# Transformer block with mLSTM, latent and ALiBi attention, Fourier mixing, MLP

A Trainium2 kernel in raw Bass, and a series of changes to it. Each change is traced through the code, then its result is given.

The kernel takes 256 tokens of width 2048 through an mLSTM branch, a latent-attention branch, sigmoid gating, a second mixer with ALiBi attention and a Fourier part, and an MLP in four slabs. Weights stream through a ring of four slots in pieces of two k-tiles, and each `project` on the tensor engine sums high and low parts of both operands into one of two alternating pairs of PSUM banks. The scalar and vector engines drain those banks and free them by raising `proj_read`, while `w_used` reports each piece the tensor engine has finished. Activations are transposed through two transpose banks, from which the scalar engine takes the high part and the vector engine the low part. Order between engines comes from semaphores compared with `Tally` counts or plain numbers; `gated` counts gate tiles that the vector engine has finished.

## The inputs

The reference program's inputs, by name, type and shape:

~~~text
x: float32 [1, 256, 2048]
positions: int32 [1, 256]
norm_g: float32 [1, 2048]
w_in: float32 [1, 2048, 15440]
gate_bias: float32 [1, 16]
conv_w: float32 [1, 4, 2048]
mlstm_norm_g: float32 [1, 2048]
w_a: float32 [1, 2048, 2048]
q_lat_g: float32 [1, 512]
kv_lat_g: float32 [1, 512]
w_uq: float32 [1, 512, 3072]
w_ukv: float32 [1, 512, 4096]
q_norm_g: float32 [1, 192]
k_norm_g: float32 [1, 192]
w_b: float32 [1, 2048, 2048]
w_out: float32 [1, 2048, 2048]
norm_mix_g_2: float32 [1, 2048]
w_in_2: float32 [1, 2048, 4096]
w_fourier_2: float32 [1, 4, 256, 256]
w_out_2: float32 [1, 2048, 2048]
norm_mlp_g_2: float32 [1, 2048]
w_up_2: float32 [1, 2048, 8192]
w_down_2: float32 [1, 8192, 2048]
norm_final_g_2: float32 [2048]
~~~

## The kernel

This version passes the check below. Parts that the changes do not touch are left out, as marked.

~~~python
import concourse.bass as bass
from concourse import mybir
from contextlib import ExitStack, contextmanager
import numpy as np
P = 128
TOK, TT = 256, 2
D = 2048
KT = D // P
CW = 512
H_A, DK_A, DV_A = 8, 128, 256
H_B, D_NOPE, D_ROPE, D_HQK = 16, 128, 64, 192
H_2, HD_2 = 8, 128
LORA = 512
FG, FD = 4, 256
N_SLABS = 4
EPS = 1e-6
BIG = 1e30
PIECE = 2 * CW
RING = 4
NORM_FULL = 8
NORM_LORA = 2
UNITS = 1 + 4 * (4 + 4 + 8 + 4 + 2 + 8) + 14 + 4 * (4 + 4 + 4) + 4 * 8 + 4 * 4 + 4 * N_SLABS * 8
CONSTS = {}
PARAMS = {}
def _columns(table, names):
    at = 0
    for name, n in names:
        table[name] = slice(at, at + n)
        at += n
    return at
N_CONSTS = _columns(CONSTS, [("ident", 128), ("attn_mask", 384), ("ml_mask", 256)])
EARLY = {}
N_EARLY = _columns(EARLY, [("tri", 128), ("ones", 128), ("inv_freq", 32)])
N_PARAMS = _columns(PARAMS, [("norm_g", 16), ("ml_g", 16), ("q_lat_g", 4), ("kv_lat_g", 4), ("q_nope_g", 1),
# ... lines 35 to 37 left out
    def __init__(self):
        self.n, self.reg, self.step = 0, None, 0
    def add(self, k=1):
        self.n += k
    def at(self, ahead=0):
        v = self.n + ahead
        return v if self.reg is None else self.reg * self.step + v
    def cycle(self, period):
        v = self.n // period + 1
        return v if self.reg is None else self.reg * (self.step // period) + v
@contextmanager
def loop(eng, count, steps):
    with eng.Fori(0, count) as i:
        first = {t: t.n for t in steps}
        for t, k in steps.items():
            t.reg, t.step = i, k
        yield i
    for t, k in steps.items():
        assert t.n == first[t] + k, (t.n - first[t], k)
        t.n, t.reg = first[t] + count * k, None
def build(nc, stream, x_in, consts_in, early_in, params_in, pos_in, dft_in, alibi_in, fg_in, wf_in, z_store, ga_store, gb_store,
          out):
    f32, f32r, i32 = mybir.dt.float32, mybir.dt.float32r, mybir.dt.int32
    ALU, ACT, AX = mybir.AluOpType, mybir.ActivationFunctionType, mybir.AxisListType
    MUL, ADD, SUB, MAX, MIN = ALU.mult, ALU.add, ALU.subtract, ALU.max, ALU.min
    ctx = ExitStack()
    with ctx:
        base = 16512
        K = 1024
        def place(name, shape, dt, kb):
            return nc.alloc_sbuf_tensor_at(name, shape, dt, offset=base + int(kb * K))
# ... lines 69 to 164 left out
        def psum(name, shape=(P, 512)):
            return ctx.enter_context(nc.psum_tensor(name, list(shape), f32))
# ... lines 167 to 171 left out
        def par_c(name, i=0):
            s = PARAMS[name]
            return par[:, s.start + i:s.start + i + 1]
        def sem(name):
            return ctx.enter_context(nc.semaphore(name))
# ... lines 177 to 238 left out
        uf_ready = sem("uf_ready")
        f_g = sem("f_g")
        f_ge = sem("f_ge")
        f_r = sem("f_r")
        f_re = sem("f_re")
        f_y = sem("f_y")
        f_hi = sem("f_hi")
        f_lo = sem("f_lo")
        relu = sem("relu")
        fg_in_s = sem("fg_in_s")
        out_ready = sem("out_ready")
        stored = sem("stored")
        def wait(eng, s, value):
            if not isinstance(value, int) or value > 0:
                eng.wait_ge(s, value)
        x_v = x_in.rearrange("(t p) d -> p t d", p=P)
        out_v = out.rearrange("(t p) d -> p t d", p=P)
        block = ctx.enter_context(nc.Block())
        PIECES = 2 * UNITS
        @block.sync
        def _(sp):
            sp.dma_start(cst[:, :], consts_in).then_inc(cst_ready, 16)
            sp.dma_start(early[:, :], early_in).then_inc(early_ready, 16)
            sp.dma_start(nat[:, :, :], x_v).then_inc(x_ready, 16)
            for u in range(RING):
# ... lines 264 to 278 left out
        def _(pool):
            pool.dma_start(pos_i[:, :], pos_in).then_inc(pos_ready, 16)
            pool.dma_start(par[:, :], params_in).then_inc(par_ready, 16)
            nc.gpsimd.memset(neg_half[:, :], -0.5).then_inc(pool_init, 1)
            nc.gpsimd.memset(v_a[:, :, :, DV_A:DV_A + 1], 1.0).then_inc(pool_init, 1)
            nc.gpsimd.memset(mrow[:, :, 0:P], 0.0).then_inc(pool_init, 1)
            pool.wait_ge(pool_init, 1)
            asked = Tally()
            def power(dst, src, width):
                asked.add()
                pool.wait_ge(pow_asked, asked.at())
                nc.gpsimd.tensor_tensor(dst, src, neg_half[:, 0:width], ALU.pow).then_inc(pow_done, 1)
            flat = lambda ap: ap.rearrange("p a b -> p (a b)")
            power(inv1[:, :], ms1[:, :], TT)
            pool.wait_ge(z_full, 1)
            pool.dma_start(z_store, z1[:, :, :]).then_inc(z_out, 16)
            power(flat(inv_l[:, :, :]), flat(ms_l[:, :, :]), 2 * TT)
            for h in range(4):
                power(ml_f[:, :], ml_ms[:, :], TT)
            pool.wait_ge(z_full, 2)
            pool.dma_start(ga_store, z2[:, :, :]).then_inc(z_out, 16)
            for h in range(4, H_A):
                power(ml_f[:, :], ml_ms[:, :], TT)
            pool.wait_ge(z_full, 3)
            pool.dma_start(gb_store, z1[:, :, :]).then_inc(z_out, 16)
            power(flat(inv_q[:, :, :]), flat(ss_q[:, :, :]), TT * H_B)
            for i in range(4):
                power(flat(inv_k[:, :, :]), flat(ss_k[:, :, :]), TT * 4)
            pool.wait_ge(w_used, RING + 2 * (1 + 4 * 30 + 14))
            pool.dma_start(yb[:, :, :], z_store).then_inc(yb_in, 16)
            pool.wait_ge(s_done, H_B)
            pool.dma_start(ga[:, :, :], ga_store).then_inc(g_in[0], 16)
            pool.dma_start(gb[:, :, :], gb_store).then_inc(g_in[1], 16)
            pool.wait_ge(w_used, RING + 2 * (1 + 4 * 30 + 14 + 4 * 8) + 1)
            pool.dma_start(yb[:, :, :], x_v).then_inc(x_again, 16)
            pool.wait_ge(gated, 8 + 4 + 8)
            pool.dma_start(alibi[:, :, :], alibi_in).then_inc(alibi_in_s, 16)
            pool.dma_start(dft[:, :, :], dft_in).then_inc(dft_in_s, 16)
            pool.dma_start(wf[:, :, :, :], wf_in).then_inc(dft_in_s, 16)
            power(inv2[:, :], ms1[:, :], TT)
            power(inv3[:, :], ms1[:, :], TT)
            pool.wait_ge(s_done, H_B + H_2)
            pool.dma_start(fg[:, :], fg_in).then_inc(fg_in_s, 16)
            power(inv4[:, :], ms1[:, :], TT)
        @block.tensor
        def _(pe):
            piece, chunk, tr = Tally(), Tally(), Tally()
            by_act, by_dve = Tally(), Tally()
            used = {by_act: t_by_act, by_dve: t_by_dve}
            readers = []
            def group(src, by, n=4):
                if len(readers) > 1:
                    pe.wait_ge(used[readers[-2]], readers[-2].at(-1 if readers[-1] is readers[-2] else 0))
                readers.append(by)
                by.add()
# ... lines 334 to 337 left out
            def from_nat(buf, g):
                return lambda b: buf[:, b % 2, (2 * g + b // 2) * P:(2 * g + b // 2 + 1) * P]
            def project(hi, lo, k0=0, pieces=NORM_FULL, slot=None, before=None):
                banks = [proj[2 * (chunk.n % 2) + t] for t in range(TT)]
                wait(pe, proj_read, (chunk.at(-1) if chunk.reg is None else chunk.at(-1)) * 2)
                for j in range(pieces):
                    if before:
                        before(j)
                    pe.wait_ge(w_rest, piece.at(1))
                    s = piece.n % RING
                    for k in range(2):
                        kt = k0 + 2 * j + k
                        wh, wl = w_hi[:, s, k * CW:(k + 1) * CW], w_lo[:, s, k * CW:(k + 1) * CW]
                        for t in range(TT):
                            ah, al = hi[:, kt, t * P:(t + 1) * P], lo[:, kt, t * P:(t + 1) * P]
                            first, end = j == 0 and k == 0, j == pieces - 1 and k == 1
                            nc.tensor.matmul(banks[t][:, :], ah, wh, start=first, stop=False)
                            nc.tensor.matmul(banks[t][:, :], ah, wl, start=False, stop=False)
                            last = nc.tensor.matmul(banks[t][:, :], al, wh, start=False, stop=end)
                    last.then_inc(w_used, 1)
                    piece.add()
                    if slot:
                        slot(j)
                chunk.add()
            def jit(buf, n0=0, n=8):
                g0 = by_dve.n - n0
                for g in range(n0, n0 + 2):
                    group(from_nat(buf, g - n0), by_dve)
                def slot(j):
                    if n0 + 2 <= j + 2 < n0 + n:
                        group(from_nat(buf, j + 2 - n0), by_dve)
                    elif n0 and j + 2 < n0 + 2:
                        pass
                def before(j):
                    if n0 <= j < n0 + n:
                        pe.wait_ge(t_by_dve, g0 + j + 1)
                return slot, before
# ... lines 375 to 413 left out
            def stg_slot(j, n, by=by_dve, more=None):
                if j == 0:
                    pe.wait_ge(staged, n)
                if j < 2:
                    group(from_nat(stg, j), by)
                if more:
                    more(j)
# ... lines 421 to 431 left out
            def mlstm_slot(h):
                def slot(j):
                    if h == 0:
                        stg_slot(j, 6)
                    if j == 1:
                        if h == 0:
                            pe.wait_ge(qk_ready, 8)
                            pe.wait_ge(m_row, 1)
                        wait(pe, ml_done, h)
                        q, k = qk_t[:, h, :], qk_t[:, H_A + h, :]
                        nc.tensor.matmul(bank_a[:, 0:TOK], k[:, 0:P], q, start=True, stop=True)
# ... lines 443 to 445 left out
                    if j == 3:
# ... lines 447 to 453 left out
                        nc.tensor.matmul(bank_a[:, 0:DV_A + 1], pt[:, 2 * P:3 * P], v_a[:, 1, h, :], start=False,
                                         stop=True).then_inc(ml_o, 1)
                return slot
            for h in range(H_A):
                project(a_hi, a_lo, slot=mlstm_slot(h))
            def q_slot(j, n, buf):
                if j == 0:
                    pe.wait_ge(staged, n)
                group(from_nat(buf, j), by_act)
# ... lines 463 to 468 left out
            def k_slot(i):
                def slot(j):
                    if j == 1:
                        pe.wait_ge(k_scaled, i)
                        group(from_nat(stg, 0), by_act)
                        group(from_nat(stg, 1), by_act)
                        group(from_nat(stg2, 0), by_act)
                return slot
# ... lines 477 to 480 left out
            def scores_b(h):
                wait(pe, s_read, h)
                r = slice(64 * (h % 2), 64 * (h % 2) + 64)
                for t, keys, to in ((0, P, 0), (1, TOK, P)):
# ... lines 485 to 489 left out
            def probs_b(h):
                pe.wait_ge(p_ready, h + 1)
                group(lambda b: stg[:, h % 2, b * P:(b + 1) * P], by_act, n=3)
                return by_act.n
            def values_b(h, n):
                pe.wait_ge(t_by_act, n)
                wait(pe, o_read, h)
                pt = stg2[:, h % 2, 0:384]
                v0, v1 = v_b[:, 0, h * P:(h + 1) * P], v_b[:, 1, h * P:(h + 1) * P]
# ... lines 499 to 503 left out
            for c in range(4):
                def slot(j, c=c):
# ... lines 506 to 508 left out
                    if second:
                        t_of[h] = probs_b(h)
                    else:
                        if h == 0:
                            pe.wait_ge(proj_read, 2 * 45)
                        scores_b(h)
                        if h:
                            values_b(h - 1, t_of[h - 1])
                project(a_hi, a_lo, slot=slot, before=ya_before if c == 0 else None)
            values_b(H_B - 1, t_of[H_B - 1])
            pe.wait_ge(o_read, H_B)
            yb_slot, yb_before = jit(yb)
            project(a_hi, a_lo, slot=yb_slot, before=yb_before)
            for c in range(3):
                project(a_hi, a_lo)
            pe.wait_ge(gated, 8 + 4 + 2)
            y_slot, y_before = jit(nat)
            def y_slot_all(j):
                if j == 2:
                    pe.wait_ge(gated, 8 + 4 + 8)
                y_slot(j)
            project(a_hi, a_lo, slot=y_slot_all, before=y_before)
            for c in range(3):
                project(a_hi, a_lo)
            pe.wait_ge(res_ready, 2)
            r_slot, r_before = jit(nat)
            def r_slot_all(j):
                if j == 2:
                    pe.wait_ge(res_ready, 8)
                r_slot(j)
            project(a_hi, a_lo, slot=r_slot_all, before=r_before)
            for i in range(4):
                project(a_hi, a_lo, slot=lambda j: stg_slot(j, 13 + i, by_act))
            project(a_hi, a_lo)
            def scores_2(h):
                wait(pe, s_read, H_B + h)
                if h == 0:
                    pe.wait_ge(t_by_act, by_act.n)
# ... lines 547 to 550 left out
            def probs_2(h):
                pe.wait_ge(p_ready, H_B + h + 1)
                group(lambda b: stg[:, h % 2, b * P:(b + 1) * P], by_act)
                return by_act.n
            def values_2(h, n):
                pe.wait_ge(t_by_act, n)
                wait(pe, o_read, H_B + h)
                pt = stg2[:, h % 2, :]
                for t in range(TT):
# ... lines 560 to 577 left out
            def positions_dft(g):
                wait(pe, f_ge, 2 * (g - 1))
                for ct in range(2):
                    for kt in range(2):
# ... lines 582 to 585 left out
            def channels_dft(g):
                pe.wait_ge(f_ge, 2 * g + 2)
                wait(pe, f_re, g)
                if g == 0:
                    pe.wait_ge(s_read, H_B + H_2)
# ... lines 591 to 596 left out
            def fourier_map(g):
                pe.wait_ge(f_re, g + 1)
                wait(pe, f_lo, g)
                if g == 0:
                    pe.wait_ge(o_read, H_B + H_2)
# ... lines 602 to 618 left out
            def mix_before(j):
                if j < 4:
                    pe.wait_ge(f_lo, j + 1)
                else:
                    pe.wait_ge(t_by_dve, g0 + j - 3)
            def mix_slot(j):
                if j < 2:
                    group(from_nat(y2, j + 2), by_dve)
# ... lines 627 to 634 left out
            with loop(pe, N_SLABS, {piece: 64, chunk: 8, tr: 8, by_dve: 8, up: 4}):
                def hidden_slot(j):
                    if j == 0:
                        pe.wait_ge(relu, up.at() * 2)
                    if j < 2:
                        group(from_nat(stg, j), by_dve)
# ... lines 641 to 645 left out
                def hidden_before(j):
                    if j == 0:
                        pe.wait_ge(t_by_dve, by_dve.at())
                    if j == 6:
                        pe.wait_ge(t_by_dve, by_dve.at())
# ... lines 651 to 655 left out
        def _(act):
            piece, done, chunk, tr, seq = Tally(), Tally(), Tally(), Tally(), Tally()
            sums = Tally()
            A = nc.scalar.activation
            def chain(ins):
                ins.then_inc(act_seq, 1)
                seq.add()
                act.wait_ge(act_seq, seq.at())
            def split(n=1):
                for _ in range(n):
# ... lines 666 to 674 left out
            def pieces(n=NORM_FULL, slot=None, ahead=True):
                for j in range(n):
                    if ahead:
                        split()
                    if slot:
                        slot(j)
                done.add(n)
            def banks():
                act.wait_ge(w_used, done.at(RING))
                b = [proj[2 * (chunk.n % 2) + t] for t in range(TT)]
                chunk.add()
                return b
            def transposed():
                act.wait_ge(t_done, tr.at(1))
                b = tbank[tr.n % 2]
                tr.add()
                return b
            def high(dst, kt, g=None, i=0):
                b = transposed()
                if g is None:
                    last = A(dst[:, kt:kt + 2, :].rearrange("p a b -> p (a b)"), b[:, :], ACT.Copy)
                else:
                    for f in range(2):
                        last = A(dst[:, kt + f, :], b[:, f * TOK:(f + 1) * TOK], ACT.Copy, scale=par_c(g, i + f))
                last.then_inc(t_hi, 1)
            def square_sum(junk, src, dst):
                wait(act, sumsq, sums.at())
                A(junk, src, ACT.Square, accum_out=dst).then_inc(sumsq, 1)
                sums.add()
# ... lines 704 to 718 left out
            def exp_slot(j):
                if j == 3:
                    act.wait_ge(m_sum, 1)
                    A(expm[:, :, :], expm[:, :, :], ACT.Exp, scale=-1.0).then_inc(m_exp, 1)
            acc = [stg2[:, j, :] for j in range(2)]
            sgm = [z2[:, 0, j * CW:(j + 1) * CW] for j in range(2)]
            def conv_slot(j):
                if j < 2:
                    tr.add()
                    act.wait_ge(conv_done, tr.at(-8))
                    A(sgm[j], acc[j], ACT.Sigmoid).then_inc(conv_sig, 1)
            def stage(inv, n):
                for t, b in enumerate(banks()):
                    last = A(stg[:, t, :], b[:, :], ACT.Copy, scale=inv[:, t:t + 1])
                    last.then_inc(proj_read, 1)
                act.wait_ge(proj_read, chunk.at() * 2)
                act.sem_inc(staged, 1)
            act.wait_ge(pow_done, 1)
            for i in range(4):
                pieces(slot=exp_slot if i == 0 else conv_slot)
                stage(inv1, i + 1)
            for i in range(4):
                pieces(slot=conv_slot if i == 0 else None)
                for t, b in enumerate(banks()):
                    A(v_a[:, t, 2 * i:2 * i + 2, 0:DV_A], b[:, :].rearrange("p (h d) -> p h d", h=2), ACT.Copy,
                      scale=inv1[:, t:t + 1]).then_inc(proj_read, 1)
            act.wait_ge(proj_read, chunk.at() * 2)
            act.sem_inc(v_ready, 8)
            tiles = Tally()
            with loop(act, 4, {piece: 16, done: 16, chunk: 2, tiles: 2}) as i:
                pieces()
                for t, b in enumerate(banks()):
                    wait(act, gated, tiles.at())
                    A(stg[:, t, :], b[:, :], ACT.Sigmoid, scale=inv1[:, t:t + 1]).then_inc(proj_read, 1)
                pieces()
                for t, b in enumerate(banks()):
                    A(stg2[:, t, :], b[:, :], ACT.Sigmoid, scale=inv1[:, t:t + 1]).then_inc(sig, 1)
                tiles.add(2)
            with loop(act, 2, {piece: 16, done: 16, chunk: 2, tiles: 4}) as i:
                for c in range(2):
                    pieces()
                    for t, b in enumerate(banks()):
                        act.wait_ge(gated, tiles.at())
                        A(stg[:, t, :], b[:, :], ACT.Sigmoid, scale=inv1[:, t:t + 1]).then_inc(sig, 1)
                    tiles.add(2)
            act.wait_ge(gated, tiles.at())
            for i in range(2):
                def lat_slot(j, i=i):
                    if i and j < 2:
                        high(lat_hi, 2 * j, "q_lat_g", 2 * j)
                pieces(slot=lat_slot)
                stage(inv1, 5 + i)
                for t in range(TT):
                    square_sum(stg2[:, t, :], stg[:, t, :], ss_l[:, i, t:t + 1])
            for h in range(H_A):
                def slot(j, h=h):
                    if h == 0 and j < 2:
                        high(lat_hi, 4 + 2 * j, "kv_lat_g", 2 * j)
# ... lines 777 to 779 left out
                    if j == 3:
                        act.wait_ge(ml_o, h + 1)
                        for t, b in enumerate((bank_b, bank_a)):
                            A(stg[:, t, 0:DV_A], b[:, 0:DV_A], ACT.Square, accum_out=ml_ss[:, t:t + 1]).then_inc(ml_q, 1)
                pieces(slot=slot)
                dst = z2 if h < 4 else z1
# ... lines 786 to 794 left out
            def out_group(dst, scale=None):
                b = transposed()
                src = b[:, :]
                if scale is None:
                    A(dst.rearrange("p a b -> p (a b)"), src, ACT.Copy).then_inc(t_by_act, 1)
                else:
                    A(dst.rearrange("p a b -> p (a b)"), src, ACT.Copy, scale=scale).then_inc(t_by_act, 1)
            act.wait_ge(pow_done, 2)
            act.wait_ge(ml_done, H_A)
            for i in range(4):
                pieces(NORM_LORA, slot=(lambda j: out_group(qn_t[:, 4 * (i - 1) + 2 * j:4 * (i - 1) + 2 * j + 2, :],
                                                            par_c("q_nope_g"))) if i else None)
                wait(act, squared, i)
                stage(inv_cq, 7 + i)
            act.wait_ge(z_out, 48)
            for i in range(2):
                pieces(NORM_LORA, slot=(lambda j: out_group(qn_t[:, 12 + 2 * j:14 + 2 * j, :], par_c("q_nope_g")))
                       if i == 0 else (lambda j: out_group(qr_t[:, 2 * j:2 * j + 2, :])))
                act.wait_ge(squared if i == 0 else staged, 4 if i == 0 else 11)
                for t, b in enumerate(banks()):
                    A(stg[:, t, :], b[:, :], ACT.Copy, scale=inv_cq[:, t:t + 1]).then_inc(proj_read, 1)
            for i in range(4):
                def slot(j, i=i):
                    if i == 0:
                        out_group(qr_t[:, 4 + 2 * j:6 + 2 * j, :])
                    elif j == 1:
                        k_groups(i - 1)
                def k_groups(i):
                    for f in range(2):
                        out_group(kn_t[:, 4 * i + 2 * f:4 * i + 2 * f + 2, :], par_c("k_nope_g"))
                    out_group(kr_t[:, 2 * i:2 * i + 2, :])
# ... lines 826 to 828 left out
                for t, b in enumerate(banks()):
                    A(stg[:, t, :], b[:, :], ACT.Copy, scale=inv_ckv[:, t:t + 1]).then_inc(proj_read, 1)
            for i in range(4):
                pieces(NORM_LORA, slot=(lambda j: k_groups(3) if j == 1 else None) if i == 0 else None)
# ... lines 833 to 837 left out
            for c in range(4):
                def slot(j, c=c):
# ... lines 840 to 842 left out
                    if second:
                        b = transposed()
                        wait(act, o_done, h - 1)
                        A(stg2[:, h % 2, 0:384], b[:, 0:384], ACT.Copy).then_inc(t_by_act, 1)
                    else:
                        act.wait_ge(b_ready, h + 1)
                        s = stg[:, h % 2, :]
                        A(s[:, 0:P], s[:, 0:P], ACT.Exp, bias=nb[:, h % 2, 0:1], scale=inv_q[:, 0, h:h + 1],
                          accum_out=den[:, h % 2, 0:1])
                        A(s[:, P:384], s[:, P:384], ACT.Exp, bias=nb[:, h % 2, 1:2], scale=inv_q[:, 1, h:h + 1],
                          accum_out=den[:, h % 2, 1:2]).then_inc(p_ready, 1)
                pieces(slot=slot)
                for t, b in enumerate(banks()):
                    A(nat[:, t, c * CW:(c + 1) * CW], b[:, :], ACT.Copy).then_inc(proj_read, 1)
            for g in range(2):
                high(a_hi, 2 * g)
            act.wait_ge(g_in[0], 16)
            act.wait_ge(g_in[1], 16)
            for c in range(4):
                def slot(j, c=c):
                    if c == 0 and j < 6:
                        high(a_hi, 2 * (j + 2))
                    if j == 6:
                        wait(act, gated, 8 + 4 + 2 * c)
                        for t in range(TT):
                            A(stg[:, t, :], ga[:, t, c * CW:(c + 1) * CW], ACT.Sigmoid).then_inc(sig, 1)
                            A(stg2[:, t, :], gb[:, t, c * CW:(c + 1) * CW], ACT.Sigmoid).then_inc(sig, 1)
                pieces(slot=slot)
                chunk.add()
            for g in range(2):
                high(a_hi, 2 * g)
            def res_squares(c, n):
                act.wait_ge(res_ready, n)
                for t in range(TT):
                    square_sum(stg2[:, t, :], nat[:, t, c * CW:(c + 1) * CW], ss2[:, t, c:c + 1])
            for c in range(4):
                def slot(j, c=c):
                    if c == 0 and j < 6:
                        high(a_hi, 2 * (j + 2))
                    if c and j == 0:
                        res_squares(c - 1, 2 * c)
# ... lines 884 to 889 left out
                def slot(j, i=i):
                    if i == 0:
                        if j < 6:
                            high(a_hi, 2 * (j + 2), "mix_g", 2 * (j + 2))
                    elif j < 2:
                        dst = (q2_t, k2_t)[(i - 1) // 2]
                        out_group(dst[:, 4 * ((i - 1) % 2) + 2 * j:4 * ((i - 1) % 2) + 2 * j + 2, :])
# ... lines 897 to 904 left out
            for c in range(2):
                def slot(j, c=c):
                    h, second = divmod(8 * c + j, 2)
                    if second:
                        b = transposed()
                        wait(act, o_done, H_B + h - 1)
                        A(stg2[:, h % 2, :], b[:, :], ACT.Copy).then_inc(t_by_act, 1)
                    else:
# ... lines 913 to 921 left out
            def dft_out(g):
                wait(act, f_r, g - 1)
                for ct in range(2):
                    act.wait_ge(f_g, 2 * g + ct + 1)
                    A(g_sb[:, g % 2, ct, :], proj[2 * (g % 2) + ct][:, :], ACT.Copy, scale=1.0 / FD).then_inc(f_ge, 1)
# ... lines 927 to 936 left out
                def slot(j, c=c):
                    if c == 0 and j < 2:
                        high(a_hi, 12 + 2 * j)
                    if c and j == 3:
                        res_squares(c - 1, 8 + 2 * c)
# ... lines 942 to 951 left out
            def slab(last):
                for c in range(8):
                    def slot(j, c=c):
                        if 1 <= c <= 4 and j < 2:
                            high(m_hi, 4 * (c - 1) + 2 * j)
                    pieces(slot=slot)
                    if c < 4:
                        for t, b in enumerate(banks()):
                            A(stg[:, t, :], b[:, :], ACT.Relu, scale=inv3[:, t:t + 1]).then_inc(proj_read, 1)
                    else:
                        chunk.add()
# ... lines 963 to 969 left out
        def _(dve):
            piece, done, chunk, tr, seq, his = (Tally() for _ in range(6))
            V = nc.vector
            def chain(ins):
                ins.then_inc(dve_seq, 1)
                seq.add()
                dve.wait_ge(dve_seq, seq.at())
            def split(n=1):
                for _ in range(n):
# ... lines 979 to 985 left out
            def pieces(n=NORM_FULL, slot=None):
                for j in range(n):
                    split()
                    if slot:
                        slot(j)
                done.add(n)
            def banks():
                dve.wait_ge(w_used, done.at(RING))
                b = [proj[2 * (chunk.n % 2) + t] for t in range(TT)]
                chunk.add()
                return b
            def low(hi, lo, kt, g=None, i=0):
                his.add()
                dve.wait_ge(t_hi, his.at())
                b = tbank[tr.n % 2]
                tr.add()
                if g is None:
                    last = V.tensor_tensor(lo[:, kt:kt + 2, :].rearrange("p a b -> p (a b)"), b[:, :],
                                           hi[:, kt:kt + 2, :].rearrange("p a b -> p (a b)").bitcast(f32), SUB)
                else:
                    for f in range(2):
                        last = V.scalar_tensor_tensor(lo[:, kt + f, :], b[:, f * TOK:(f + 1) * TOK], par_c(g, i + f),
                                                      hi[:, kt + f, :].bitcast(f32), MUL, SUB)
                last.then_inc(t_by_dve, 1)
            def mean(dst, src, n):
                V.tensor_scalar(dst, src, 1.0 / n, EPS, MUL, ADD).then_inc(pow_asked, 1)
            two_pi = 2 * np.pi
            c1 = 6.28125
            c2 = float(np.float32(np.round((two_pi - c1) * 2 ** 21) / 2 ** 21))
            c3 = float(np.float32(two_pi - c1 - c2))
            magic = 1.5 * 2 ** 23
            pi_f = float(np.nextafter(np.float32(np.pi), np.float32(0)))
            dve.wait_ge(pos_ready, 16)
            dve.wait_ge(cst_ready, 16)
            dve.wait_ge(early_ready, 16)
            chain(V.tensor_copy(pos_f[:, :], pos_i[:, :]))
            for t in range(TT):
                ang, k, r = sin[:, t, :], tmp[:, t, :], cos[:, t, :]
                chain(V.tensor_scalar(ang, early[:, EARLY["inv_freq"]], pos_f[:, t:t + 1], None, MUL))
# ... lines 1025 to 1052 left out
            def rope(dst, src, tmp_s, cs, sn):
                x1, x2 = src[..., 0:32], src[..., 32:64]
                d1, d2 = dst[..., 0:32], dst[..., 32:64]
                V.tensor_tensor(d1, x1, cs, MUL).then_inc(dve_seq, 1)
                seq.add()
                chain(V.tensor_tensor(d2, x2, sn, MUL))
                chain(V.tensor_tensor(d1, d1, d2, SUB))
                V.tensor_tensor(d2, x2, cs, MUL).then_inc(dve_seq, 1)
                seq.add()
                chain(V.tensor_tensor(x1, x1, sn, MUL))
# ... lines 1063 to 1091 left out
            def conv_slot(j, i):
                if j < 2:
# ... lines 1094 to 1096 left out
                    for n in range(4):
                        for f in range(2):
# ... lines 1099 to 1105 left out
                            if n < 3:
                                last.then_inc(dve_seq, 1)
                                seq.add()
                        if n < 3:
                            dve.wait_ge(dve_seq, seq.at())
                    last.then_inc(conv_done, 1)
                    dve.wait_ge(conv_done, 2 * i + j + 1)
# ... lines 1113 to 1123 left out
            for i in range(3):
                pieces()
                chunk.add()
            tiles = Tally()
            with loop(dve, 4, {piece: 16, done: 16, chunk: 2, tiles: 2, seq: 2}) as i:
                pieces()
                chunk.add()
                pieces()
                for t, b in enumerate(banks()):
                    tiles.add()
                    dve.wait_ge(sig, tiles.at())
                    chain(V.tensor_tensor(stg2[:, t, :], stg2[:, t, :], stg[:, t, :], MUL))
                    V.scalar_tensor_tensor(nat[:, t, bass.ds(i * CW, CW)], b[:, :], inv1[:, t:t + 1], stg2[:, t, :], MUL,
                                           MUL).then_inc(gated, 1)
                    dve.wait_ge(gated, tiles.at())
                    dve.sem_inc(proj_read, 1)
            with loop(dve, 2, {piece: 16, done: 16, chunk: 2, tiles: 4}) as i:
                for c in range(2):
                    pieces()
                    for t, b in enumerate(banks()):
                        tiles.add()
                        dve.wait_ge(sig, tiles.at())
                        V.scalar_tensor_tensor(z1[:, t, bass.ds(i * (2 * CW) + c * CW, CW)], b[:, :], inv1[:, t:t + 1],
                                               stg[:, t, :], MUL, MUL).then_inc(gated, 1)
                        dve.wait_ge(gated, tiles.at())
                        dve.sem_inc(proj_read, 1)
            dve.sem_inc(z_full, 1)
            for i in range(2):
                def lat_slot(j, i=i):
                    if i and j < 2:
                        low(lat_hi, lat_lo, 2 * j, "q_lat_g", 2 * j)
                pieces(slot=lat_slot)
                chunk.add()
            mask = cst[:, CONSTS["ml_mask"]]
            for h in range(H_A):
                def slot(j, h=h):
                    if h == 0 and j < 2:
# ... lines 1161 to 1163 left out
                        mean(ms_l[:, :, :], ss_l[:, :, :], LORA)
                    e, pt = stg2[:, 0, 0:384], stg2[:, 1, 0:384]
                    if j == 1:
                        dve.wait_ge(ml_s, h + 1)
                        V.scalar_tensor_tensor(e[:, 0:TOK], bank_b[:, 0:TOK], a_nat[:, 0, h:h + 1], mask, SUB,
                                               MAX).then_inc(ml_e, 1)
                        V.scalar_tensor_tensor(e[:, TOK:384], bank_b[:, P:TOK], a_nat[:, 1, h:h + 1], mask[:, 0:P], SUB,
                                               MAX).then_inc(ml_e, 1)
                    if j == 2:
                        dve.wait_ge(ml_w, h + 1)
                        V.scalar_tensor_tensor(pt, bank_a[:, 0:384], DK_A ** -0.5, e, MUL, MUL).then_inc(ml_p, 1)
                    if j == 3:
                        dve.wait_ge(ml_q, 2 * h + 2)
                        if h == 0:
                            dve.wait_ge(m_exp, 1)
                        for t, b in enumerate((bank_b, bank_a)):
                            V.tensor_scalar(ml_t[:, t:t + 1], b[:, DV_A:DV_A + 1], -1.0, None, MUL).then_inc(dve_seq, 1)
                            seq.add()
                        dve.wait_ge(dve_seq, seq.at())
                        for t, b in enumerate((bank_b, bank_a)):
                            chain(V.scalar_tensor_tensor(ml_r[:, t:t + 1], b[:, DV_A:DV_A + 1], expm[:, t, h:h + 1],
                                                         ml_t[:, t:t + 1], MAX, MAX))
                        chain(V.reciprocal(ml_r[:, :], ml_r[:, :]))
                        chain(V.tensor_tensor(ml_t[:, :], ml_r[:, :], ml_r[:, :], MUL))
                        chain(V.tensor_tensor(ml_t[:, :], ml_t[:, :], ml_ss[:, :], MUL))
                        mean(ml_ms[:, :], ml_t[:, :], DV_A)
                    if j == 4:
                        dve.wait_ge(pow_done, 3 + h)
                        chain(V.tensor_tensor(ml_r[:, :], ml_f[:, :], ml_r[:, :], MUL))
                        for t, b in enumerate((bank_b, bank_a)):
                            o = nat[:, t, h * DV_A:(h + 1) * DV_A]
                            last = V.scalar_tensor_tensor(o, b[:, 0:DV_A], ml_r[:, t:t + 1], o, MUL, MUL)
                        last.then_inc(ml_done, 1)
                pieces(slot=slot)
                chunk.add()
            def squares(buf, width, dst):
                for t in range(TT):
                    V.tensor_tensor(stg2[:, t, :], buf[:, t, :], buf[:, t, :], MUL).then_inc(dve_seq, 1)
                    seq.add()
                for t in range(TT):
                    dve.wait_ge(dve_seq, seq.at(t - 1) if t == 0 else seq.at(-1))
                    if t:
                        dve.sem_inc(squared, 1)
                    last = V.tensor_reduce(dst(t), stg2[:, t, :].rearrange("p (h d) -> p h d", d=width), AX.X, ADD)
                    last.then_inc(dve_seq, 1)
                    seq.add()
                dve.wait_ge(dve_seq, seq.at())
            for i in range(4):
                def slot(j, i=i):
                    if i:
                        tr.add()
                pieces(NORM_LORA, slot=slot)
                chunk.add()
                dve.wait_ge(proj_read, chunk.at() * 2)
                squares(stg, D_NOPE, lambda t: ss_q[:, t, 4 * i:4 * i + 4])
            for i in range(2):
                pieces(NORM_LORA)
# ... lines 1221 to 1271 left out
            for c in range(4):
                def slot(j, c=c):
# ... lines 1274 to 1284 left out
                    dve.wait_ge(s_read, h + 1)
                    V.tensor_reduce(nmax[:, h % 2, 0:1], s[:, 0:P], AX.X, MAX, negate=True).then_inc(dve_seq, 1)
                    seq.add()
                    chain(V.tensor_reduce(nmax[:, h % 2, 1:2], s[:, P:384], AX.X, MAX, negate=True))
# ... lines 1289 to 1300 left out
            for c in range(4):
                def slot(j, c=c):
                    if c == 0 and j < 6:
                        low(a_hi, a_lo, 2 * (j + 2))
                    if j == 7:
                        for t in range(TT):
                            y = nat[:, t, c * CW:(c + 1) * CW]
                            dve.wait_ge(sig, 8 + 8 + 4 * c + 2 * t + 2)
                            V.tensor_tensor(y, y, stg[:, t, :], MUL).then_inc(dve_seq, 1)
                            seq.add()
                pieces(slot=slot)
                for t, b in enumerate(banks()):
                    y = nat[:, t, c * CW:(c + 1) * CW]
                    V.tensor_tensor(stg2[:, t, :], b[:, :], stg2[:, t, :], MUL).then_inc(proj_read, 1)
                    dve.wait_ge(proj_read, chunk.at(-1) * 2 + t + 1)
                    dve.wait_ge(dve_seq, seq.at())
                    V.tensor_tensor(y, y, stg2[:, t, :], ADD).then_inc(gated, 1)
            def add_chunk(c, other):
                for t, b in enumerate(banks()):
                    o = nat[:, t, c * CW:(c + 1) * CW]
                    V.tensor_tensor(o, b[:, :], other[:, t, c * CW:(c + 1) * CW], ADD).then_inc(res_ready, 1)
                    res.add()
                    dve.wait_ge(res_ready, res.at())
                    dve.sem_inc(proj_read, 1)
# ... lines 1325 to 1332 left out
            def mean_of_chunks(n):
                dve.wait_ge(sumsq, n)
                chain(V.tensor_reduce(ss1[:, :], ss2[:, :, :], AX.X, ADD))
                mean(ms1[:, :], ss1[:, :], D)
# ... lines 1337 to 1339 left out
            def in2_slot(j):
                if j < 6:
                    low(a_hi, a_lo, 2 * (j + 2), "mix_g", 2 * (j + 2))
# ... lines 1343 to 1371 left out
            for g in range(FG):
                dve.wait_ge(f_r, g + 1)
                wait(dve, f_y, g)
                V.tensor_copy(re_sb[:, :, :].rearrange("p a b -> p (a b)"), bank_a[:, :]).then_inc(f_re, 1)
                dve.wait_ge(f_hi, g + 1)
# ... lines 1377 to 1380 left out
            for c in range(4):
                pieces(slot=(lambda j: low(a_hi, a_lo, 12 + 2 * j) if j < 2 else None) if c == 0 else None)
                add_chunk(c, nat)
            for g in range(8):
                low(a_hi, a_lo, 2 * g, "mlp_g", 2 * g)
            mean_of_chunks(14 + 8)
            hid = Tally()
            def slab():
                for c in range(8):
                    def slot(j, c=c):
                        if 1 <= c <= 4 and j < 2:
                            low(m_hi, m_lo, 4 * (c - 1) + 2 * j)
                    pieces(slot=slot)
                    if c < 4:
                        chunk.add()
                        for t in range(TT):
                            dve.wait_ge(proj_read, chunk.at(-1) * 2 + t + 1)
                            V.tensor_tensor(stg[:, t, :], stg[:, t, :], stg[:, t, :], MUL).then_inc(relu, 1)
                    else:
                        add_chunk(c - 4, nat)
            with loop(dve, N_SLABS - 1, {piece: 64, done: 64, chunk: 8, tr: 8, his: 8, res: 8}):
                slab()
            slab()
            dve.wait_ge(sumsq, 22 + 2)
            mean(ms1[:, :], ss1[:, :], D)
            dve.wait_ge(fg_in_s, 16)
            dve.wait_ge(pow_done, 18)
            for t in range(TT):
                V.scalar_tensor_tensor(nat[:, t, :], nat[:, t, :], inv4[:, t:t + 1], fg[:, :], MUL, MUL).then_inc(out_ready, 1)
def _units(w):
    k, n = w.shape
    v = w.reshape(k // 512, 4, P, n // CW, CW).transpose(3, 0, 2, 1, 4)
    return v.reshape(-1, P, 4 * CW)
# ... lines 1414 to 1476 left out
def kernel(**inputs):
# ... lines 1478 to 1495 left out
    ap = {n: nc.dram_tensor(n, a.shape, mybir.dt.from_np(a.dtype), kind="ExternalInput").ap() for n, a in arrays.items()}
    stores = [nc.dram_tensor(n, (P, TT, D), f32, kind="Internal").ap() for n in ("z_store", "ga_store", "gb_store")]
    out = nc.dram_tensor("out", (TOK, D), f32, kind="ExternalOutput").ap()
# ... lines 1499 to 1502 left out
~~~

## The check

Each version is built for the chip and then run in the instruction-level simulator with its race detector on. The run must end, and the outputs must be finite and agree with the reference within bounds. A version can fail by a data race (a PSUM bank conflict among them), a semaphore race, a deadlock, NaN or inf, wrong values, a read of memory that it has not written, or a refusal by the build. The simulator fills memory that was never written with NaN and refuses most reads of bytes that still belong to an earlier tile.

## Change 1, to the kernel above

~~~diff
--- before.py
+++ after.py
@@ -248,6 +248,7 @@
         fg_in_s = sem("fg_in_s")
         out_ready = sem("out_ready")
         stored = sem("stored")
+        GATED_IN = 2 + 8 + 8
         def wait(eng, s, value):
             if not isinstance(value, int) or value > 0:
                 eng.wait_ge(s, value)
@@ -311,7 +312,7 @@
             pool.dma_start(gb[:, :, :], gb_store).then_inc(g_in[1], 16)
             pool.wait_ge(w_used, RING + 2 * (1 + 4 * 30 + 14 + 4 * 8) + 1)
             pool.dma_start(yb[:, :, :], x_v).then_inc(x_again, 16)
-            pool.wait_ge(gated, 8 + 4 + 8)
+            pool.wait_ge(gated, GATED_IN + 8)
             pool.dma_start(alibi[:, :, :], alibi_in).then_inc(alibi_in_s, 16)
             pool.dma_start(dft[:, :, :], dft_in).then_inc(dft_in_s, 16)
             pool.dma_start(wf[:, :, :, :], wf_in).then_inc(dft_in_s, 16)
@@ -521,11 +522,11 @@
             project(a_hi, a_lo, slot=yb_slot, before=yb_before)
             for c in range(3):
                 project(a_hi, a_lo)
-            pe.wait_ge(gated, 8 + 4 + 2)
+            pe.wait_ge(gated, GATED_IN + 2)
             y_slot, y_before = jit(nat)
             def y_slot_all(j):
                 if j == 2:
-                    pe.wait_ge(gated, 8 + 4 + 8)
+                    pe.wait_ge(gated, GATED_IN + 8)
                 y_slot(j)
             project(a_hi, a_lo, slot=y_slot_all, before=y_before)
             for c in range(3):
@@ -748,7 +749,7 @@
             with loop(act, 4, {piece: 16, done: 16, chunk: 2, tiles: 2}) as i:
                 pieces()
                 for t, b in enumerate(banks()):
-                    wait(act, gated, tiles.at())
+                    act.wait_ge(gated, tiles.at(2))
                     A(stg[:, t, :], b[:, :], ACT.Sigmoid, scale=inv1[:, t:t + 1]).then_inc(proj_read, 1)
                 pieces()
                 for t, b in enumerate(banks()):
@@ -758,10 +759,10 @@
                 for c in range(2):
                     pieces()
                     for t, b in enumerate(banks()):
-                        act.wait_ge(gated, tiles.at())
+                        act.wait_ge(gated, tiles.at(2))
                         A(stg[:, t, :], b[:, :], ACT.Sigmoid, scale=inv1[:, t:t + 1]).then_inc(sig, 1)
                     tiles.add(2)
-            act.wait_ge(gated, tiles.at())
+            act.wait_ge(gated, tiles.at(2))
             for i in range(2):
                 def lat_slot(j, i=i):
                     if i and j < 2:
@@ -863,7 +864,7 @@
                     if c == 0 and j < 6:
                         high(a_hi, 2 * (j + 2))
                     if j == 6:
-                        wait(act, gated, 8 + 4 + 2 * c)
+                        act.wait_ge(gated, GATED_IN + 2 * c)
                         for t in range(TT):
                             A(stg[:, t, :], ga[:, t, c * CW:(c + 1) * CW], ACT.Sigmoid).then_inc(sig, 1)
                             A(stg2[:, t, :], gb[:, t, c * CW:(c + 1) * CW], ACT.Sigmoid).then_inc(sig, 1)
@@ -1009,6 +1010,7 @@
                 last.then_inc(t_by_dve, 1)
             def mean(dst, src, n):
                 V.tensor_scalar(dst, src, 1.0 / n, EPS, MUL, ADD).then_inc(pow_asked, 1)
+            dve.sem_inc(gated, 2)
             two_pi = 2 * np.pi
             c1 = 6.28125
             c2 = float(np.float32(np.round((two_pi - c1) * 2 ** 21) / 2 ** 21))
@@ -1135,7 +1137,7 @@
                     chain(V.tensor_tensor(stg2[:, t, :], stg2[:, t, :], stg[:, t, :], MUL))
                     V.scalar_tensor_tensor(nat[:, t, bass.ds(i * CW, CW)], b[:, :], inv1[:, t:t + 1], stg2[:, t, :], MUL,
                                            MUL).then_inc(gated, 1)
-                    dve.wait_ge(gated, tiles.at())
+                    dve.wait_ge(gated, tiles.at(2))
                     dve.sem_inc(proj_read, 1)
             with loop(dve, 2, {piece: 16, done: 16, chunk: 2, tiles: 4}) as i:
                 for c in range(2):
@@ -1145,7 +1147,7 @@
                         dve.wait_ge(sig, tiles.at())
                         V.scalar_tensor_tensor(z1[:, t, bass.ds(i * (2 * CW) + c * CW, CW)], b[:, :], inv1[:, t:t + 1],
                                                stg[:, t, :], MUL, MUL).then_inc(gated, 1)
-                        dve.wait_ge(gated, tiles.at())
+                        dve.wait_ge(gated, tiles.at(2))
                         dve.sem_inc(proj_read, 1)
             dve.sem_inc(z_full, 1)
             for i in range(2):
~~~

The change has the vector engine add 2 to `gated` at the start, raises the printed waits on `gated` to match, and counts 2 + 8 + 8 instead of 8 + 4 in the later ones. Two things are to be checked: whether `gated` really reaches every count built on `GATED_IN`, and whether each `tiles.at(2)` wait names exactly the tiles that its `tiles.at()` wait named.

`dve.sem_inc(gated, 2)` stands before the vector engine's first computation and waits for nothing. The loop of 4 then adds 2 per trip, 8 in all, and the loop of 2 adds 4 per trip, another 8. The count is then 18, which is `GATED_IN`. The later `for c in range(4)` loop adds 2 per chunk and ends at 26, which is `GATED_IN + 8`. The scalar engine's `GATED_IN + 2 * c` asks only for chunks before `c`. The tensor engine asks for 20 and 26 behind the four projections those chunks need, and Pool asks for 26 behind its loads of `ga` and `gb`. No wait stands in front of its own supplier.

`tiles` counts tiles alone. In the first scalar loop `tiles.at(2)` is 2i + 2, the early 2 plus 2i tiles; in the second it is 2 plus 8 + 4i + 2c tiles; after it, 18 covers all sixteen. On the vector engine `tiles.add()` comes first, so tile k asks for k + 2, reached only when tile k completes. `sig` has no early counts and keeps `tiles.at()`.

Verdict: it passes the check.

Result: the version passed the check.

## Change 2, on top of change 1

~~~diff
--- before.py
+++ after.py
@@ -312,7 +312,7 @@
             pool.dma_start(gb[:, :, :], gb_store).then_inc(g_in[1], 16)
             pool.wait_ge(w_used, RING + 2 * (1 + 4 * 30 + 14 + 4 * 8) + 1)
             pool.dma_start(yb[:, :, :], x_v).then_inc(x_again, 16)
-            pool.wait_ge(gated, GATED_IN + 8)
+            pool.wait_ge(gated, 8 + 4 + 8)
             pool.dma_start(alibi[:, :, :], alibi_in).then_inc(alibi_in_s, 16)
             pool.dma_start(dft[:, :, :], dft_in).then_inc(dft_in_s, 16)
             pool.dma_start(wf[:, :, :, :], wf_in).then_inc(dft_in_s, 16)
@@ -522,7 +522,7 @@
             project(a_hi, a_lo, slot=yb_slot, before=yb_before)
             for c in range(3):
                 project(a_hi, a_lo)
-            pe.wait_ge(gated, GATED_IN + 2)
+            pe.wait_ge(gated, 8 + 4 + 2)
             y_slot, y_before = jit(nat)
             def y_slot_all(j):
                 if j == 2:
~~~

The change returns two waits on `gated`, Pool's before the `alibi`, `dft` and `wf` loads and the tensor engine's before `jit(nat)`, to 8 + 4 + 8 and 8 + 4 + 2. Two things are to be checked: whether every access to the bytes those loads overwrite is finished before they start, and whether the first chunk of `nat` is final before `jit(nat)` transposes it.

In the version it starts from, `gated` is 18 before the `yb` chunks and 26 after them. Pool's preceding `w_used` wait asks for 335 pieces above `RING`; the 335th is piece 0 of the projection on `nat`. That piece follows `before(0)`, which waits for that projection's first `low`. The `yb` loop issues `low` only under `if c == 0 and j < 6:`, so this one is queued behind all eight `ADD`s and behind the wait for `sig` 32, the last reads of `ga` and `gb`. The Trainium skill's page "PSUM — Partial Sum Buffer" calls the VectorE queue strict FIFO, so this `low` goes through the engine behind the `ADD`s. What 26 would prove is thus already proved, and asking for 20 gives up nothing.

The wait for 14 is below 18 and orders nothing. But `yb` projection c = 3 is chunk 52 and waits for `proj_read` 102, both multiplies of c = 1. Those follow `sig` 22 and 24, raised after `act.wait_ge(gated, GATED_IN + 2 * c)` asked for 20. Columns 0 to 511 are therefore final before `jit(nat)` reads them.

Verdict: it passes the check.

Result: the version passed the check.

## Change 3, to the kernel above

~~~diff
--- before.py
+++ after.py
@@ -1173,7 +1173,7 @@
                         dve.wait_ge(ml_w, h + 1)
                         V.scalar_tensor_tensor(pt, bank_a[:, 0:384], DK_A ** -0.5, e, MUL, MUL).then_inc(ml_p, 1)
                     if j == 3:
-                        dve.wait_ge(ml_q, 2 * h + 2)
+                        dve.wait_ge(ml_o, h + 1)
                         if h == 0:
                             dve.wait_ge(m_exp, 1)
                         for t, b in enumerate((bank_b, bank_a)):
@@ -1185,6 +1185,7 @@
                                                          ml_t[:, t:t + 1], MAX, MAX))
                         chain(V.reciprocal(ml_r[:, :], ml_r[:, :]))
                         chain(V.tensor_tensor(ml_t[:, :], ml_r[:, :], ml_r[:, :], MUL))
+                        dve.wait_ge(ml_q, 2 * h + 2)
                         chain(V.tensor_tensor(ml_t[:, :], ml_t[:, :], ml_ss[:, :], MUL))
                         mean(ml_ms[:, :], ml_t[:, :], DV_A)
                     if j == 4:
@@ -1201,9 +1202,7 @@
                     V.tensor_tensor(stg2[:, t, :], buf[:, t, :], buf[:, t, :], MUL).then_inc(dve_seq, 1)
                     seq.add()
                 for t in range(TT):
-                    dve.wait_ge(dve_seq, seq.at(t - 1) if t == 0 else seq.at(-1))
-                    if t:
-                        dve.sem_inc(squared, 1)
+                    dve.wait_ge(dve_seq, seq.at(t - 1))
                     last = V.tensor_reduce(dst(t), stg2[:, t, :].rearrange("p (h d) -> p h d", d=width), AX.X, ADD)
                     last.then_inc(dve_seq, 1)
                     seq.add()
@@ -1395,7 +1394,7 @@
                         chunk.add()
                         for t in range(TT):
                             dve.wait_ge(proj_read, chunk.at(-1) * 2 + t + 1)
-                            V.tensor_tensor(stg[:, t, :], stg[:, t, :], stg[:, t, :], MUL).then_inc(relu, 1)
+                            V.tensor_tensor(stg[:, t, :], stg[:, t, :], stg[:, t, :], MUL).then_inc(relu, 2)
                     else:
                         add_chunk(c - 4, nat)
             with loop(dve, N_SLABS - 1, {piece: 64, done: 64, chunk: 8, tr: 8, his: 8, res: 8}):
~~~

The change waits on `ml_o` before the denominator reads and on `ml_q` only before `ml_ss`, simplifies the wait in `squares` and drops its `squared` increment, and makes each `relu` increment 2. Two things are to be checked: whether `squared` reaches every count that the scalar engine waits for, and whether `relu` reaching `up.at() * 2` means that both halves of that chunk's `stg` are squared.

The diff removes `dve.sem_inc(squared, 1)`, one count for each `squares` call, while `wait(act, squared, i)` and the wait after it ask for 1 to 4. Those counts are gone, a second fault. `up.at() * 2` asks for two counts a chunk, and `stg[:, 0, :]` alone now supplies two, so it no longer proves both halves: a third. Both stand behind the eight mLSTM heads in program order, so neither is met first.

At head 0, slot 3, the scalar engine passes `act.wait_ge(ml_o, h + 1)` and squares `b[:, 0:DV_A]` of `bank_b`, then of `bank_a`, raising `ml_q`. The vector engine now passes the same `ml_o` count, and `m_exp` comes from an `Exp` issued before those squares. It then reads `b[:, DV_A:DV_A + 1]` of `bank_b`; the moved `ml_q` wait comes only after these reads. Column 256 is disjoint from 0 to 255 but shares the bank and all partitions. The Trainium skill's page "PSUM — Partial Sum Buffer" counts two engines reading one bank and quadrant at once as a collision that the hardware does not arbitrate. Nothing orders the pair.

Verdict: it fails with a data race.

Result: the version failed with a data race.

~~~text
PsumBankConflict: PSUM bank conflict (core 0): DVE READ(bank_b) and the earlier Activation READ(bank_b) both use PSUM bank 7, partitions 0-31, and nothing orders them: the earlier instruction is Activation instruction #275 and engine DVE is only synchronized with Activation instructions through #274. Two engines may not access one 2048-byte PSUM bank within the same 32-partition quadrant at the same time, reads included and whether or not their bytes overlap (here partitions 0-127 on Activation and 0-127 on DVE): the bank is one single-ported RAM per partition and the hardware does not arbitrate. On trn2 the NEFF runs to completion and NRT reports TRAINIUM_NC_ERROR_TYPE_PSUM_COLLISION (NRT_EXEC_COMPLETED_WITH_ERR, code 1004), a colliding read can return corrupted data and a colliding Activation or DVE write is mostly dropped; measured for every pairing of a PE write, an Activation read or write and a DVE read or write in one block, clean across quadrants and across banks. Order the two with a semaphore wait, or put them on different banks. (neuron-cc's scheduler fences such pairs, in a pass concourse does not run; Tile serializes the accesses to each PSUM bank.)
[cut]
~~~

## Change 4, on top of change 1

~~~diff
--- before.py
+++ after.py
@@ -1137,7 +1137,7 @@
                     chain(V.tensor_tensor(stg2[:, t, :], stg2[:, t, :], stg[:, t, :], MUL))
                     V.scalar_tensor_tensor(nat[:, t, bass.ds(i * CW, CW)], b[:, :], inv1[:, t:t + 1], stg2[:, t, :], MUL,
                                            MUL).then_inc(gated, 1)
-                    dve.wait_ge(gated, tiles.at(2))
+                    dve.wait_ge(gated, tiles.at())
                     dve.sem_inc(proj_read, 1)
             with loop(dve, 2, {piece: 16, done: 16, chunk: 2, tiles: 4}) as i:
                 for c in range(2):
@@ -1147,7 +1147,7 @@
                         dve.wait_ge(sig, tiles.at())
                         V.scalar_tensor_tensor(z1[:, t, bass.ds(i * (2 * CW) + c * CW, CW)], b[:, :], inv1[:, t:t + 1],
                                                stg[:, t, :], MUL, MUL).then_inc(gated, 1)
-                        dve.wait_ge(gated, tiles.at(2))
+                        dve.wait_ge(gated, tiles.at())
                         dve.sem_inc(proj_read, 1)
             dve.sem_inc(z_full, 1)
             for i in range(2):
~~~

The change returns the vector engine's own two waits on `gated`, each just before it raises `proj_read`, from `tiles.at(2)` to `tiles.at()`. Two things are to be checked: whether the read of bank `b` is complete when `proj_read` frees that bank for the tensor engine, and whether the last writes of `z1` are complete when `z_full` lets Pool store it.

In the version it starts from, `gated` holds 2 plus the number of finished tiles. Tile k reads bank `b` in `V.scalar_tensor_tensor` and adds its count on completion. The restored wait asks for k, which is true with k - 2 tiles finished, so `dve.sem_inc(proj_read, 1)` goes out with the read of `b` unproved. The tensor engine comes back to that pair of banks only after a whole further chunk of 8 pieces in the other pair.

The last trip of the loop of 2 has i = 1 and c = 1; tiles 15 and 16 write columns 1536 to 2047 of `z1[:, 0]` and `z1[:, 1]`. The wait behind tile 16 asks for 16 = 2 + 14, so it opens with both writes possibly in flight. `dve.sem_inc(z_full, 1)` follows and, as a sequencer instruction, does not wait for the engine to finish. `pool.wait_ge(z_full, 1)` then releases `pool.dma_start(z_store, z1[:, :, :])`, whose source is the whole of `z1`. No semaphore orders that read behind tiles 15 and 16, which is a data race.

Verdict: it fails with a data race.

Result: the version failed with a data race.

~~~text
RaceCondition: Single-core race (core 0)
READ(z1_59) without proper synchronization with prior op WRITE(z1_59) which is DVE instruction #330, but this READ is only synchronized with DVE instructions through #325. The current op is SDMA packets on SWDGE queue 0 (qPoolDynamic) engines 0,1,2,3,4,5,6,7,8,9,10,11,12,13,14,15 (#2 on engine 0).
Prior Instruction I-10595 : DVE TensorScalarPtr out=[dt.float32@z1_59_set:R[DVE_tmp_10593][[4096, 128], [1, 512]]] in=[dt.float32@proj0_set:[[512, 128], [1, 512]], dt.float32@inv1_105_set:[[2, 128], [1, 1]], dt.float32@stg_92_set:[[1024, 128], [1, 512]]] op0=AluOpType.mult reverse0=False op1=AluOpType.mult reverse1=False apply_transpose=False is_tensor_scalar_addr=False is_scalar_tensor_tensor=True is_tensor_tensor_scan=False negate_second_output=False  update:S[gated]++1
[cut]
~~~
